# A change to a kernel

A Trainium2 kernel in Tile. Each change is traced through the code before it is run; then its result is given, and at the end why.

## The inputs

From the reference program:

~~~python
D_MODEL = 2048
BATCH = 1
SEQ = 256
DEPTH = 1
HEAD_DIM = 128
NSA_HEADS = 8
NSA_KV_HEADS = 2
SB_HEADS = 8
ROT_DIM = HEAD_DIM // 4
ROPE_THETA = 500000.0
CMP_LEN = 32
CMP_STRIDE = 16
SEL_LEN = 64
SEL_TOPN = 16
WINDOW = 512
FORCE_BONUS = 1000.0
QBLOCK = 128
SEL_QBLOCK = 32
MEM_LEN = 256
X_HEADS = 4
N_GROUPS = 4
EXPERTS_PER_GROUP = 8
N_EXPERTS = N_GROUPS * EXPERTS_PER_GROUP
D_EXPERT = 512
TOPK_IN_GROUP = 2
EPS = 1e-6
NSA_Q_W = NSA_HEADS * HEAD_DIM
NSA_KV_W = NSA_KV_HEADS * HEAD_DIM
SB_W = SB_HEADS * HEAD_DIM
X_W = X_HEADS * HEAD_DIM
IN_SIZES = (NSA_Q_W,) + (NSA_KV_W,) * 6 + (3 * NSA_HEADS, SB_W, SB_W, SB_W, D_MODEL, D_MODEL)
IN_WIDTH = sum(IN_SIZES)
kernel_name = "hybrid_nsa_stickbreak_hmoe_block"
~~~

The reference program's inputs, by name, type and shape:

~~~text
x: float32 [1, 256, 2048]
mem: float32 [1, 256, 2048]
positions: int32 [1, 256]
g_mix: float32 [1, 2048]
w_in: float32 [1, 2048, 9752]
cmp_pe_k: float32 [1, 32, 128]
cmp_w1_k: float32 [1, 4096, 128]
cmp_w2_k: float32 [1, 128, 128]
cmp_pe_v: float32 [1, 32, 128]
cmp_w1_v: float32 [1, 4096, 128]
cmp_w2_v: float32 [1, 128, 128]
w_br_nsa: float32 [1, 1024, 2048]
w_br_sb: float32 [1, 1024, 2048]
w_o: float32 [1, 2048, 2048]
g_cross: float32 [1, 2048]
g_mem: float32 [1, 2048]
w_cq: float32 [1, 2048, 512]
w_ck: float32 [1, 2048, 512]
w_cv: float32 [1, 2048, 512]
w_co: float32 [1, 512, 2048]
g_moe: float32 [1, 2048]
w_rg: float32 [1, 2048, 4]
b_rg: float32 [1, 4]
w_re: float32 [1, 2048, 32]
b_re: float32 [1, 32]
w_eg: float32 [1, 4, 8, 2048, 512]
w_eu: float32 [1, 4, 8, 2048, 512]
w_ed: float32 [1, 4, 8, 512, 2048]
g_final: float32 [2048]
~~~

## The kernel

This version passes the check below. Parts that the changes do not touch are left out, as marked.

~~~python
# ... lines 1 to 6 stand in the diff
import concourse.tile as tile
from concourse import mybir
from concourse._compat import with_exitstack
F32 = mybir.dt.float32
F32R = mybir.dt.float32r
BF = mybir.dt.bfloat16
I32 = mybir.dt.int32
AF = mybir.ActivationFunctionType
OP = mybir.AluOpType
AX = mybir.AxisListType
P = 128
D = 2048
T = 256
NEG = -1e30
EPS = 1e-6
SCALE = 128.0 ** -0.5
NE = 32
SL = 32
# ... lines 25 to 35 stand in the diff
        e = math.floor(math.log2(r)) - 5
        c = math.floor(r / 2.0 ** e) * 2.0 ** e
        parts.append(c)
        r -= c
    parts.append(r)
    return parts
_CST = {}
def _constants():
    p = np.arange(P)[:, None]
    c = np.arange(P)[None, :]
    parts = [
        ("ident", (p == c).astype(np.float32)),
        ("lneg", np.where(p >= c, -1.0, 0.0)),
        ("nones", np.full((P, P), -1.0)),
    ]
    parts.append(("vis", np.concatenate([(p >= 31).astype(np.float32), np.ones((P, 1))], 1)))
    parts.append(("iota", np.broadcast_to(np.arange(1, SL + 1), (P, SL))))
    inv = np.float32(500000.0) ** (-np.arange(16, dtype=np.float32) * np.float32(2.0 / 32))
    parts.append(("inv", np.broadcast_to(inv, (P, 16))))
    s = np.zeros((P, 32))
    s[np.arange(P), np.arange(P) % 32] = 1.0
    parts.append(("fold", s))
    parts.append(("desc", np.broadcast_to(64.0 - np.arange(8), (P, 8))))
    off = 0
    for n, a in parts:
        _CST[n] = (off, a.shape[1])
        off += a.shape[1]
    return np.ascontiguousarray(np.concatenate([a for _, a in parts], 1).astype(np.float32))
def _constants_bf():
    p = np.arange(P)[:, None]
    c = np.arange(P)[None, :]
    blk = np.arange(16)[None, :]
    parts = [p == c, np.where(c > p, NEG, 0.0), np.where(p >= c, NEG, 0.0), p < c, np.ones((P, P))]
    e, f = np.arange(8)[:, None], np.arange(8)[None, :]
    ahead = np.concatenate([f < e, f > e], 1).reshape(1, P)
    parts.append(np.broadcast_to(ahead, (P, P)))
    parts += [np.where((blk < 15) & (16 * blk + 31 <= p + i * P), 0.0, NEG) for i in range(2)]
    return np.ascontiguousarray(np.concatenate(parts, 1).astype(ml_dtypes.bfloat16))
_CST_ARRAY = _constants()
_CSTB_ARRAY = _constants_bf()
class Pump:
# ... lines 77 to 79 left out
    def add(self, gen, name=None):
        self.queue.append((gen, name))
    def now(self, gen, name=None):
        self.active.insert(0, (gen, name, True))
    def step(self):
        while self.queue and sum(not x[2] for x in self.active) < self.width:
            self.active.append((*self.queue.popleft(), False))
# ... lines 87 to 92 left out
    def until(self, *names):
        for _ in range(4000):
# ... lines 95 to 98 left out
    def wait(self, *names):
        while not all(n in self.done for n in names):
            yield
    def take(self, n=1):
        while self.banks < n:
            yield
        self.banks -= n
    def give(self, n=1):
        self.banks += n
@with_exitstack
def tile_block(ctx: ExitStack, tc: tile.TileContext, A, out, stop=None, dbg=None):
    nc = tc.nc
    mm = nc.tensor.matmul
    V, S = nc.vector, nc.scalar
    manual = ctx.enter_context(ExitStack())
    if MANUAL:
# ... lines 115 to 122 stand in the diff
    gap2 = ctx.enter_context(tc.tile_pool(name="gap2", bufs=1))
    gapr = ctx.enter_context(tc.tile_pool(name="gapr", bufs=1, side="right"))
    for pool, n in ((gap, 40), (gap2, 48), (gapr, 56)):
        pool.tile([P, n], F32, name="gap")
    att_stack, whl_stack = ExitStack(), ExitStack()
    att = att_stack.enter_context(tc.tile_pool(name="att", bufs=2))
    whl = whl_stack.enter_context(tc.tile_pool(name="whl", bufs=3, side="right"))
    pump = Pump(4)
    def a4(shape, dt, name):
        return big.tile(shape, dt, name=name, tag="a4")
    def wload(ap, pool=None):
        t = (pool or wpool).tile(list(ap.shape), F32, name="w", tag="w")
        nc.sync.dma_start(t, ap)
        return t
    def tap(name, ap):
        if dbg is not None and "d_" + name in dbg:
            nc.sync.dma_start(dbg["d_" + name], ap)
    def psum(tag, name="pt"):
        return ps.tile([P, 512], F32, name=name, tag=tag)
    def tok(i):
        return slice(i * P, (i + 1) * P)
    def split(hi, lo, src, scale=None):
        if scale is None:
            S.copy(hi, src)
            V.tensor_tensor(lo, src, hi.bitcast(F32), op=OP.subtract)
        else:
            S.activation(hi, src, AF.Copy, scale=scale)
            V.scalar_tensor_tensor(lo, src, scale, hi.bitcast(F32), op0=OP.mult, op1=OP.subtract)
    gains = cst.tile([P, 4, 16], F32, name="gains")
    ct = cst.tile([P, _CST_ARRAY.shape[1]], F32, name="ct")
    ctb = cst.tile([P, _CSTB_ARRAY.shape[1]], BF, name="ctb")
# ... lines 154 to 159 left out
    def load_small():
        nc.sync.dma_start(ct, A["cst"])
        nc.sync.dma_start(ctb, A["cstb"])
        nc.sync.dma_start(pos_i, A["pos"])
        nc.sync.dma_start(peT, A["peT"])
        nc.sync.dma_start(w2, A["w2"])
        nc.sync.dma_start(gw, A["w_g"])
        nc.sync.dma_start(wr, A["w_r"])
        nc.sync.dma_start(br, A["b_r"].to_broadcast([P, 36]))
    def C(n):
        o, w = _CST[n]
# ... lines 171 to 203 stand in the diff
    def k_steps(acc, q, L, last):
        for hh in range(2):
            wh, wl = next_half()
            hi, lo = L
            for jj in range(2):
                j = 2 * hh + jj
                for i in range(2):
                    mm(acc[i], hi[:, j, tok(i)], wh[:, jj], start=q + j == 0, stop=False)
                    mm(acc[i], hi[:, j, tok(i)], wl[:, jj], start=False, stop=False)
                    mm(acc[i], lo[:, j, tok(i)], wh[:, jj], start=False, stop=last and j == 3)
# ... lines 214 to 221 left out
    def slab(nq, L, finish, name, pre=None):
        if count[0] >= 2:
            pump.until(f"slab{count[0] - 2}")
        acc = [psum("acc", "acc") for _ in range(2)]
# ... lines 226 to 230 left out
    def rstd_of(ss, name, keep):
        v = sm.tile([P, 2], F32, name="rv")
        V.tensor_scalar(v, ss, 1.0 / D, EPS, op0=OP.mult, op1=OP.add)
        r = keep.tile([P, 2], F32, name=name)
        S.activation(r, v, AF.Sqrt)
        V.reciprocal(r, r)
        t = sm.tile([P, 2], F32, name="rt")
        V.tensor_tensor(t, r, r, op=OP.mult)
        V.tensor_tensor(t, t, v, op=OP.mult)
# ... lines 240 to 253 stand in the diff
        yield
        res[name] = rstd_of(s2, name, cst)
    R = {}
    identb, causb, strb, befb, oneb, aheadb = (ctb[:, x * P:x * P + P] for x in range(6))
    cmpb = ctb[:, 6 * P:].rearrange("p (i c) -> p i c", i=2)
# ... lines 259 to 271 stand in the diff
            V.scalar_tensor_tensor(ang, nrot, -float(c), ang, op0=OP.mult, op1=OP.add)
            yield
        V.tensor_scalar(ang, ang, 3.1415925, -3.1415925, op0=OP.min, op1=OP.max)
        S.activation(sinx[:, :, 16:32], ang, AF.Sin)
        V.tensor_scalar(sinx[:, :, 0:16], sinx[:, :, 16:32], -1.0, None, op0=OP.mult)
        S.activation(ang, ang, AF.Abs)
        V.tensor_scalar(ang, ang, -1.0, math.pi / 2, op0=OP.mult, op1=OP.add)
# ... lines 279 to 285 stand in the diff
        V.tensor_scalar(R["nrx"], R["rx"], -1.0, None, op0=OP.mult)
    def natural(acc, scale, n=512):
        nat = att.tile([P, 512], F32, name="nat")
        S.activation(nat[:, :n], acc, AF.Copy, scale=scale)
        return nat
    def rope(nat, i, nh):
        x = nat[:, :nh * P].rearrange("p (h d) -> p h d", h=nh)
# ... lines 293 to 300 left out
    def to_T(nat, n, dst, i):
        yield from pump.take()
        tp = psum("att", "tp")
        for x in range(n):
            nc.tensor.transpose(tp[:, tok(x)], nat[:, tok(x)], ident)
        yield
        V.tensor_copy(dst[:, :, tok(i)], tp[:, :n * P].rearrange("p (h t) -> p h t", h=n))
        pump.give()
    kvcT = a4([P, 4, T], F32, "kvcT")
    def fin_kvc(acc):
        yield from pump.wait("scales", "tables")
        for i in range(2):
            nat = natural(acc[i], R["rx"][:, i:i + 1])
            yield
            rope(nat, i, 2)
            yield
            yield from to_T(nat, 4, kvcT, i)
    kcT = cst.tile([P, 2, 16], F32, name="kcT")
    vc = cst.tile([16, 2, P], F32, name="vc")
    def compress():
        hid = []
        for b in range(2):
            xb = a4([P, 32, 32], F32, "xb")
# ... lines 324 to 366 left out
    def fin_kv(c):
        def fin(acc):
            yield from pump.wait("scales", "tables")
            for i in range(2):
                nat = natural(acc[i][:, :256], R["rx"][:, i:i + 1], 256)
# ... lines 372 to 379 left out
    def fin_T(dst, scale, roped):
        def fin(acc):
            for i in range(2):
                nat = natural(acc[i], R[scale][:, i:i + 1])
# ... lines 384 to 396 left out
    def head_gates():
        gs = a4([P, 16, 64], F32R, "gs")
# ... lines 399 to 407 left out
        gc = att.tile([64, T], F32, name="gc", bufs=1)
        S.copy(gc, gp[:64, :T])
        yield
        for i in range(2):
            mm(gp[:, 256 + 32 * i:288 + 32 * i], gc[:, tok(i)], C("fold")[:64], start=True, stop=True)
        yield
        for i in range(2):
            S.activation(gn[:, i], gp[:, 256 + 32 * i:280 + 32 * i], AF.Exp, scale=R["nrx"][:, i:i + 1])
        pump.give()
        V.tensor_scalar(gn, gn, 1.0, None, op0=OP.add)
        V.reciprocal(gn, gn)
    OA = [(a4([P, 4, T], F32R, "oh"), a4([P, 4, T], F32R, "ol")) for _ in range(2)]
    QN = [None, None]
    unit = {}
    def cmp_part(kv, i):
# ... lines 423 to 425 left out
        cp = psum("att", "cp")
        cv = cp[:, :64].rearrange("p (h c) -> p h c", h=4)
        for hh in range(4):
            mm(cv[:, hh], QN[kv][:, hh, tok(i)], kcT[:, kv], start=True, stop=False)
            mm(cv[:, hh], identb, cmpb[:, i], start=False, stop=True)
        yield
        m = sm.tile([P, 4], F32, name="cm")
        V.tensor_reduce(out=m, in_=cv, axis=AX.X, op=OP.max, negate=True)
        pc = sm.tile([P, 4, 16], F32, name="pc")
        V.tensor_tensor(pc, cv, m[:, :, None].to_broadcast([P, 4, 16]), op=OP.add)
        pump.give()
        S.activation(pc, pc, AF.Exp)
        yield
        den = sm.tile([P, 4], F32, name="cden")
        V.tensor_reduce(out=den, in_=pc, axis=AX.X, op=OP.add)
        V.reciprocal(den, den)
        gsel = gn[:, i].rearrange("p (h b) -> p h b", b=3)[:, h0:h0 + 4, 0]
        V.scalar_tensor_tensor(den, den, C("vis")[:, i:i + 1], gsel, op0=OP.mult, op1=OP.mult)
        V.tensor_tensor(pc, pc, den[:, :, None].to_broadcast([P, 4, 16]), op=OP.mult)
        yield
        yield from pump.take()
        pct = psum("att", "pct")
# ... lines 448 to 454 stand in the diff
    def sel_head(kv, i, hh):
        n, nb, h = (i + 1) * P, 2 * (i + 1), kv * 4 + hh
        qT = QN[kv]
        yield from pump.wait(f"q{kv}", "kv0", "kv1", "head_gates")
        if hh == 0:
            yield from pump.wait(("pv", kv - 1, i) if kv else "compress")
            unit[kv, i, "PT"] = att.tile([P, nb, 4, P], F32, name=f"PT{i}", tag=f"PT{i}", bufs=1)
        PT = unit[kv, i, "PT"]
        yield from pump.take()
        sp = psum("att", "sp")
        sv = sp[:, :2 * n].rearrange("p (b s) -> p b s", b=2)
        mm(sv, qT[:, hh, tok(i)], kswT[:, kv:4:2, :n], start=True, stop=False)
        mm(sv[:, :, i * P:], identb, causb[:, None, :].to_broadcast([P, 2, P]), start=False, stop=True)
        yield
        m = sm.tile([P, 2], F32, name="m")
        V.tensor_reduce(out=m, in_=sv, axis=AX.X, op=OP.max, negate=True)
        pn = att.tile([P, 2, T], F32, name="pn", bufs=3)
        den = sm.tile([P, 2], F32, name="den")
        for b in range(2):
            S.activation(pn[:, b, :n], sv[:, b], AF.Exp, bias=m[:, b:b + 1], accum_out=den[:, b:b + 1])
# ... lines 475 to 482 left out
        tp = psum("att", "tp")
        for x in range(nb):
            b, j = divmod(x, i + 1)
            nc.tensor.transpose(tp[:, tok(x)], pn[:, b, tok(j)], ident)
        yield
        S.copy(PT[:, :, hh], tp[:, :nb * P].rearrange("p (x t) -> p x t", x=nb))
        pump.give()
    def pv_part(kv, i):
        nb = 2 * (i + 1)
        yield from pump.wait(("cmp", kv, i), *((kv, i, hh) for hh in range(4)))
        yield from pump.take()
        PT = unit[kv, i, "PT"]
        o = psum("att", "o")
# ... lines 496 to 511 left out
    def sb_pair(g, pr):
# ... lines 513 to 517 left out
        if pr == 0:
            OB[g] = (a4([P, 4, T], F32R, "oh"), a4([P, 4, T], F32R, "ol"))
        Z, AT = [], []
        for x in range(2):
            hh = 2 * pr + x
            z = psum("att", "z")
            mm(z[:, 0:T], kT[:, hh, 0:P], qT[:, hh], start=True, stop=True, skip_group_check=True)
            mm(z[:, 0:P], identb, strb, start=False, stop=True, skip_group_check=True)
            mm(z[:, T:T + P], kT[:, hh, P:T], qT[:, hh, P:T], start=False, stop=True, skip_group_check=True)
            mm(z[:, T:T + P], identb, strb, start=False, stop=True, skip_group_check=True)
            Z.append(z)
        yield
        E = att.tile([P, 2, 384], F32, name="sbe", bufs=1)
        for x in range(2):
            S.activation(E[:, x], Z[x][:, :384], AF.Abs)
        yield
        S.activation(E, E, AF.Exp, scale=-1.0)
        yield
        S.activation(E, E, AF.Ln, bias=1.0)
# ... lines 537 to 544 left out
        for x in range(2):
            AT.append(att.tile([P, 384], F32, name="sba", tag="sba"))
            S.activation(AT[x], Z[x][:, :384], AF.Exp)
# ... lines 548 to 550 left out
        o = psum("att", "o")
        ov = o.rearrange("p (h t) -> p h t", h=2)
        for x in range(2):
            hh = 2 * pr + x
            mm(ov[:, x], v[:, 0, tok(hh)], AT[x][:, :T], start=True, stop=False, skip_group_check=True)
            mm(ov[:, x, P:], v[:, 1, tok(hh)], AT[x][:, T:], start=False, stop=True, skip_group_check=True)
        yield
        oh, ol = OB[g]
# ... lines 559 to 568 stand in the diff
            k = 4 * q + j
            split(L[q][0][:, j], L[q][1][:, j], t[:, j], gains[:, gi, k:k + 1])
            yield
    nc.sync.dma_start(gains, A["gains"])
    warm = sm.tile([P, 2], F32, name="rv")
    nc.gpsimd.memset(warm, 0.0)
    S.activation(warm, warm, AF.Square)
    zt = a4([P, 512], BF, "zt")
    nc.gpsimd.memset(zt, 0.0)
# ... lines 578 to 592 stand in the diff
        split(w0[n][0][:, jj], w0[n][1][:, jj], raw[0][:, j])
    halves[0], halves[1] = w0
    st["split"] = 2
    def x_rest():
        for q in range(1, 4):
            yield from xT_split(xt[q], q, 0, XL)
    first = [psum("acc", "acc") for _ in range(2)], [psum("att", "acc") for _ in range(2)]
    pump.banks -= 2
    pump.now(x_rest(), "x_rest")
    for q in every:
        while len(XL) <= q:
            pump.step()
        if q == 2:
# ... lines 606 to 612 stand in the diff
    evacuate(first[0], fin_kvc, "kvc")
    evacuate(first[1], fin_kv(0), "kv0")
    pump.add(compress(), "compress")
    pump.add(head_gates(), "head_gates")
    slab(4, XL, fin_kv(1), "kv1")
    for kv in range(2):
        QN[kv] = a4([P, 4, T], F32, "qT")
        slab(4, XL, fin_T(QN[kv], "rxs", True), f"q{kv}")
        add_nsa(kv)
    for g in range(2):
        KQV[g] = (a4([P, 4, T], F32, "kT"), a4([P, 4, T], F32, "qT"), a4([P, 2, 512], F32, "v"))
        slab(4, XL, fin_T(KQV[g][0], "rx", False), f"sk{g}")
        slab(4, XL, fin_T(KQV[g][1], "rxs", False), f"sq{g}")
        slab(4, XL, fin_nat(KQV[g][2], "rx"), f"sv{g}")
        for pr in range(2):
            pump.add(sb_pair(g, pr), ("sb", g, pr))
    def fin_gate(dst):
        def fin(acc):
            for i in range(2):
                S.activation(dst[:, i], acc[i], AF.Sigmoid, scale=R["rx"][:, i:i + 1])
# ... lines 633 to 635 left out
    for s in every:
        GA.append(a4([P, 2, 512], F32, "ga"))
# ... lines 638 to 645 left out
    for s in every:
# ... lines 647 to 649 left out
    def fin_yb(s, gb):
        def fin(acc):
            mh, ml = a4([P, 4, T], F32R, "mh"), a4([P, 4, T], F32R, "ml")
            ML.append((mh, ml))
            for i in range(2):
# ... lines 655 to 658 left out
                tp = psum("att", "tp")
# ... lines 660 to 666 left out
    for s in every:
        gb = a4([P, 2, 512], F32, "gb")
# ... lines 669 to 672 left out
    def squares(xr, ss, s, acc):
        for i in range(2):
            S.activation(acc[i], xr[:, i], AF.Square, accum_out=ss[:, i, s:s + 1])
    def turn(xr, pr):
        tp = psum("att", "tp").rearrange("p (a t) -> p a t", a=2)
        for a in range(2):
            for i in range(2):
                nc.tensor.transpose(tp[:, a, tok(i)], xr[:, i, tok(2 * pr + a)], ident)
        return tp
    def fin_o(s, xr):
        def fin(acc):
# ... lines 684 to 686 left out
            ch, cl = a4([P, 4, T], F32R, "ch"), a4([P, 4, T], F32R, "cl")
            for pr in range(2):
                yield from pump.take()
                tp = turn(xr, pr)
                yield
                for a in range(2):
                    j = 2 * pr + a
                    split(ch[:, j], cl[:, j], tp[:, a], gains[:, 1, 4 * s + j:4 * s + j + 1])
                pump.give()
            CL.append((ch, cl))
# ... lines 697 to 699 left out
    for s in every:
        xr = a4([P, 2, 512], F32, "x1")
        nc.gpsimd.dma_start(xr, A["x_slab"][s])
        X1.append(xr)
        slab(4, ML, fin_o(s, xr), f"o{s}", pre=pre_o if s == 0 else None)
# ... lines 705 to 719 stand in the diff
        yield
        r1 = rstd_of(s2, "r1", cst)
        R["r1s"] = cst.tile([P, 2], F32, name="r1s")
        V.tensor_scalar(R["r1s"], r1, SCALE, None, op0=OP.mult)
    def fin_cq(acc):
        yield from x_scale()
        yield from fin_T(qcT, "r1s", False)(acc)
    def fin_ck(acc):
        yield from pump.wait("mem")
        yield from fin_T(kmT, "rm", False)(acc)
    pump.add(mem_T(), "mem")
# ... lines 731 to 736 stand in the diff
        sp = psum("att", "sp").rearrange("p (i s) -> p i s", i=2)
        for i in range(2):
            mm(sp[:, i], qcT[:, hh, tok(i)], kmT[:, hh], start=True, stop=True)
        yield
        m = sm.tile([P, 2], F32, name="m")
        V.tensor_reduce(out=m, in_=sp, axis=AX.X, op=OP.max, negate=True)
        pn = att.tile([P, 2, T], F32, name="pn", bufs=3)
        den = sm.tile([P, 2], F32, name="den")
        for i in range(2):
            S.activation(pn[:, i], sp[:, i], AF.Exp, bias=m[:, i:i + 1], accum_out=den[:, i:i + 1])
# ... lines 747 to 753 left out
        tp = psum("att", "tp").rearrange("p (j t) -> p j t", j=2)
        for j in range(2):
            for i in range(2):
                nc.tensor.transpose(tp[:, j, tok(i)], pn[:, i, tok(j)], ident)
        yield
        if hh == 0:
            unit["x"] = att.tile([P, 4, 2, T], F32, name="PT1", tag="PT1", bufs=1)
        pT = unit["x"][:, hh]
        V.tensor_copy(pT, tp)
        pump.give()
        yield from pump.wait("cv")
        yield from pump.take()
        o = psum("att", "o")
        for j in range(2):
            mm(o[:, :T], vm[:, j, tok(hh)], pT[:, j], start=j == 0, stop=j == 1)
        yield
        split(OC[0][:, hh], OC[1][:, hh], o[:, :T])
        pump.give()
    pump.width = 3
    for hh in range(4):
        pump.add(cross(hh), ("x", hh))
    slab(4, MX, fin_nat(vm, "rm"), "cv")
    pump.until(*(("x", hh) for hh in range(4)))
    ss2 = cst.tile([P, 2, 4], F32, name="ss2")
    whole, parts = [slice(0, 512)], [slice(0, 256), slice(256, 512)]
    s2 = sm.tile([P, 2], F32, name="s2")
    V.tensor_scalar(s2, OC[0][:, 3, 0:2].bitcast(F32), 0.0, None, op0=OP.is_gt)
    S.activation(s2, s2, AF.Sqrt)
    pump.banks -= 1
    lp = psum("att", "lp")
    X2 = X1
    NT = []
    def logits(s):
        for j in range(4):
            k = 4 * s + j
            for i in range(2):
                mm(lp[:, i * 36:i * 36 + 36], NT[s][:, j, tok(i)], wr[:, k], start=k + i == 0, stop=k == 15,
                   skip_group_check=True)
    def fin_co(s):
        xr = X2[s]
        def fin(acc):
# ... lines 795 to 800 left out
            NT.append(a4([P, 4, T], F32, "nt"))
# ... lines 802 to 809 left out
                                gains[:, 3, 4 * s + 2 * pr:4 * s + 2 * pr + 2, None].to_broadcast([P, 2, T]), op=OP.mult)
            pump.give(2)
            if s < 3:
                squares(xr, ss2, s, acc)
            if s != 2:
# ... lines 815 to 828 stand in the diff
    s2 = sm.tile([P, 2], F32, name="s2")
    V.tensor_reduce(out=s2, in_=ss2, axis=AX.X, op=OP.add)
    r2 = rstd_of(s2, "r2", cst)
    def r_(shape, name):
        return rt.tile(shape, F32, name=name)
    def bc(ap, axis, shape):
        return ap.unsqueeze(axis).to_broadcast(shape)
# ... lines 836 to 838 left out
    wp = psum("acc", "wp")
    mm(wp[:36, :72], lg[:, 0], lg.rearrange("p i e -> p (i e)"), start=True, stop=True)
    for _ in range(WARM):
# ... lines 842 to 844 left out
        V.tensor_reduce(out=m, in_=src, axis=AX.X, op=OP.max)
        q = r_([P, 2, n], name + "q")
        V.tensor_tensor(q, src, bc(m, 2, [P, 2, n]), op=OP.is_equal)
        dsc = bc(C("desc")[:, :n], 1, [P, 2, n])
        V.tensor_tensor(q, q, dsc, op=OP.mult)
        f = r_([P, 2], name + "f")
        V.tensor_reduce(out=f, in_=q, axis=AX.X, op=OP.max)
        V.tensor_tensor(q, dsc, bc(f, 2, [P, 2, n]), op=OP.is_equal)
# ... lines 853 to 858 left out
    V.tensor_reduce(out=ein, in_=ein4.rearrange("p i g e -> p i e g"), axis=AX.X, op=OP.add)
    cmp = a4([P, 2, 8, 16], F32, "gs")
    for h, op in enumerate((OP.is_ge, OP.is_gt)):
# ... lines 862 to 864 left out
    V.tensor_reduce(out=place, in_=cmp, axis=AX.X, op=OP.add)
    sel = rt.tile([P, 2, 4, 8], BF, name="sel")
# ... lines 867 to 875 left out
    for _ in range(2):
        mm(wp, identb, ctb[:, :512], start=True, stop=True)
    slot = r_([P, 2, 32], "slot")
# ... lines 879 to 882 left out
    count_i = rt.tile([P, 32], I32, name="count_i")
    def combine():
        eg = r_([P, 2, 4], "eg")
        V.tensor_tensor(eg, lg[:, :, 0:4], bc(gm, 2, [P, 2, 4]), op=OP.subtract)
        S.activation(eg, eg, AF.Exp)
        pg = r_([P, 2], "pg")
        V.tensor_reduce(out=pg, in_=eg, axis=AX.X, op=OP.add)
        o1, o2, m1, w2e = r_([P, 2, 8], "o1"), r_([P, 2, 8], "o2"), r_([P, 2], "m1"), r_([P, 2], "w2e")
        V.tensor_scalar(o1, place, 0.0, None, op0=OP.is_equal)
        V.tensor_reduce(out=m1, in_=ein, axis=AX.X, op=OP.max)
        V.tensor_scalar(o2, place, 1.0, None, op0=OP.is_equal)
        V.tensor_tensor(ein, ein, o2, op=OP.mult)
        V.tensor_reduce(out=w2e, in_=ein, axis=AX.X, op=OP.add)
        V.tensor_tensor(w2e, w2e, m1, op=OP.subtract)
        S.activation(w2e, w2e, AF.Exp)
        w1e = r_([P, 2], "w1e")
        V.scalar_tensor_tensor(w1e, w2e, 1.0, pg, op0=OP.add, op1=OP.mult)
        V.reciprocal(w1e, w1e)
        V.tensor_tensor(w2e, w2e, w1e, op=OP.mult)
        V.tensor_tensor(o1, o1, bc(w1e, 2, [P, 2, 8]), op=OP.mult)
        V.tensor_tensor(o2, o2, bc(w2e, 2, [P, 2, 8]), op=OP.mult)
        V.tensor_tensor(o1, o1, o2, op=OP.add)
        V.tensor_tensor(comb4, bc(o1, 2, [P, 2, 4, 8]), og4, op=OP.mult)
        rk = psum("acc", "rk")
        for i in range(2):
            mm(rk[:, 64:96], oneb, sel[:, i], start=i == 0, stop=i == 1)
        V.tensor_copy(count_i, rk[:, 64:96])
        most = r_([P, 1], "most")
        V.tensor_reduce(out=most, in_=rk[:, 64:96], axis=AX.X, op=OP.max)
        V.tensor_copy(most_i, most)
    if stop == "front":
        combine()
        for s in every:
            nc.sync.dma_start(dbg["x2"][:, :, s], X2[s])
# ... lines 917 to 931 stand in the diff
        loaded[0] += 1
        if n in early:
            return early[n]
        if n in LATER:
# ... lines 936 to 945 stand in the diff
            XT[g] = ([], mo.tile([P, 2, 4, SL], F32, name="pg_", bufs=1))
            for i in range(2):
                for e in range(4):
                    V.tensor_scalar(XT[g][1][:, i, e], C("iota"), slot[:, i, 4 * g + e:4 * g + e + 1],
                                    r2[:, i:i + 1], op0=OP.is_equal, op1=OP.mult)
        L, pg_ = XT[g]
        if u % 2 == 0:
            L.append(a4([P, 8, P], F32, "xt"))
        gp = psum("att", "gx").rearrange("p (a t) -> p a t", a=4)
        for a in range(4):
            for i in range(2):
                mm(gp[:, a], X2[u][:, i, tok(a)], pg_[:, i].rearrange("p e s -> p (e s)"), start=i == 0, stop=i == 1)
        V.tensor_tensor(L[u // 2][:, 4 * (u % 2):4 * (u % 2) + 4], gp,
                        gains[:, 3, 4 * u:4 * u + 4, None].to_broadcast([P, 4, P]), op=OP.mult)
    def scatter(g, pT, ds, s, c):
        if len(YS) == s:
            YS.append(a4([P, 2, 512], F32, "y"))
        for i in range(2):
            yp = psum("att", "yp")[:, c]
            for x in range(2):
                mm(yp, pT[:, i], ds[:, x], start=x == 0, stop=x == 1)
            V.tensor_tensor(YS[s][:, i, c], (X2 if g == 0 else YS)[s][:, i, c], yp, op=OP.add)
# ... lines 968 to 971 left out
    def final_gains():
        rows = [a4([1, 1024], F32, "gs") for _ in range(2)]
        for h in range(2):
            nc.gpsimd.dma_start(rows[h], A["g_final"][:, h * 1024:(h + 1) * 1024])
        for h in range(2):
            GF.append(a4([P, 2, 512], F32, "gf"))
            for x in range(2):
                gp = psum("att", "gp")
                mm(gp, C("nones")[0:1], rows[h][:, x * 512:(x + 1) * 512], start=True, stop=True)
                S.activation(GF[h][:, x], gp, AF.Copy, scale=-1.0)
        YG.extend(a4([P, 2, 512], F32, "yg") for _ in every)
    def measure(s, c):
        col = 4 if c.start else s
        for i in range(2):
            junk = psum("att", "junk")
            S.activation(junk[:, c], YS[s][:, i, c], AF.Square, accum_out=ss3[:, i, col:col + 1])
        for i in range(2):
            nc.gpsimd.tensor_tensor(YG[s][:, i, c], YS[s][:, i, c], GF[s // 2][:, s % 2, c], op=OP.mult)
    def placing(g):
        pcm = mo.tile([P, 2, 4, SL], F32, name="pcm", bufs=1)
# ... lines 992 to 996 left out
        tq = psum("att", "tq")
        for i in range(2):
            nc.tensor.transpose(tq[:, tok(i)], pcm[:, i].rearrange("p e s -> p (e s)"), ident)
        pT = mo.tile([P, 2, P], F32R, name="pT")
        V.tensor_scalar(pT.rearrange("p a b -> p (a b)"), tq[:, :T], 0.0, None, op0=OP.is_gt)
        cw = mo.tile([P, 1], F32, name="cw")
        V.tensor_reduce(out=cw, in_=tq[:, :T], axis=AX.X, op=OP.add)
        return pT, cw
    pend = deque()
    for g in range(NG):
        last = g == NG - 1
        if g == NG - 2:
            final_gains()
        H = []
        for y in range(2):
            gu = psum("acc", "gu")
# ... lines 1013 to 1024 stand in the diff
            if y == 0:
                gs2 = a4([P, 2, 512], F32, "gs")
            gs = gs2[:, y]
            S.copy(gs, gu)
            if y == 0:
# ... lines 1030 to 1032 left out
            tp = psum("att", "tp").rearrange("p (f e a s) -> p f e a s", f=4, e=2, a=2)
            for f in range(4):
                nc.tensor.transpose(tp[:, f].rearrange("p e a s -> p (e a s)"), gs[:, tok(f)], ident)
            h = mo.tile([P, 4, 2, SL], F32, name="h", bufs=3)
            S.activation(h, tp[:, :, :, 0], AF.Silu)
            V.tensor_tensor(h, h, tp[:, :, :, 1], op=OP.mult)
            H.append(h)
        if last:
# ... lines 1041 to 1047 stand in the diff
                    mm(dd[SL * e:SL * e + SL], H[e // 2][:, f, e % 2], wd[e](f), start=f == 0, stop=f == 3)
            if not last and c.start == 0:
                gather_unit(g + 1, s)
            ds = a4([P, 2, 512], F32R, "ds")[:, :, c]
            split(ds[:, 0], ds[:, 1], dd, cw)
            pend.append((g, pT, ds, s, c))
            if s:
                scatter(*pend.popleft())
    scatter(*pend.popleft())
    manual.close()
    full = nc.values_load(most_i[0:1, 0:1], min_val=0, max_val=T)
    with tc.If(full > SL):
        over = mo.tile([P, 2, 32], F32, name="over")
        V.tensor_scalar(over, slot, float(SL), None, op0=OP.is_gt)
        V.tensor_tensor(over, over, comb, op=OP.mult)
        dg = mo.tile([P, 2, P], F32, name="pT")
        tmp = mo.tile([P, 2], F32, name="co")
        for i in range(2):
            V.tensor_scalar(dg[:, i], ident, r2[:, i:i + 1], None, op0=OP.mult)
        XA = []
        for q in range(4):
            xt = a4([P, 4, T], F32, "xt")
            for j in range(4):
                gp = psum("att", "gx")
                for i in range(2):
# ... lines 1073 to 1109 stand in the diff
        S.activation(tmp, ss3[:, :, 4], AF.Sqrt)
    s2 = sm.tile([P, 2], F32, name="s2")
    V.tensor_reduce(out=s2, in_=ss3, axis=AX.X, op=OP.add)
    r3 = rstd_of(s2, "r3", rt)
    for s in every:
        V.tensor_scalar(YG[s][:, 0], YG[s][:, 0], r3[:, 0:1], None, op0=OP.mult)
        S.activation(YG[s][:, 1], YG[s][:, 1], AF.Copy, scale=r3[:, 1:2])
        nc.sync.dma_start(out[:, :, s * 512:(s + 1) * 512].rearrange("i p c -> p i c"), YG[s])
_IN_ORDER = [1024, 1536, 0, 512, 2048, 3608, 2584, 4632, 4120, 3096, 5144] + [5656 + 512 * s for s in range(8)]
def layout(inputs):
    f = {k: np.asarray(v) for k, v in inputs.items()}
    cc = np.ascontiguousarray
    def slabs(w, cols):
# ... lines 1123 to 1153 stand in the diff
    return A
def kernel(**inputs):
# ... lines 1156 to 1162 stand in the diff
    with tile.TileContext(nc) as tc:
        tile_block(tc, A, out)
    r = _run(nc, [{"in_" + n: a for n, a in arrays.items()}], core_ids=[0])
    return r.results[0]["out"].reshape(1, T, D)
~~~

## The check

Each version is built for the chip and then run in the instruction-level simulator with its race detector on. The run must end, and the outputs must be finite and agree with the reference within bounds. A version can fail by a data race, a semaphore race, a deadlock, NaN or inf, wrong values, a read of memory that it has not written, or a refusal by the build. The simulator fills memory that was never written with NaN and refuses most reads of bytes that still belong to an earlier tile. Tile gives a tile its slot at its first write; tiles of one tag take their slots in the order in which the code first writes them, while other ready work may be reordered; a deadlock over slots is found when the kernel is built.

## Change 1, to the kernel above

~~~diff
--- before.py
+++ after.py
@@ -1,6 +1,7 @@
 import math
 from collections import deque
 from contextlib import ExitStack
+from functools import partial
 import ml_dtypes
 import numpy as np
 import concourse.bass as bass
@@ -25,11 +26,9 @@
 NG = NE // 4
 TWO_PI_PARTS = 6
 MANUAL = False
-LENT = 4
-EXTRA = 0
 WARM = 9
 WARM0 = 9
-LATER = (17, 19, 21)
+LATER = (9,)
 def _pi_parts():
     r, parts = 2.0 * math.pi, []
     for _ in range(TWO_PI_PARTS - 1):
@@ -115,8 +114,8 @@
         manual.enter_context(tc.manual_schedule())
     cst = ctx.enter_context(tc.tile_pool(name="cst", bufs=1))
     gap = ctx.enter_context(tc.tile_pool(name="gap", bufs=1))
-    big = ctx.enter_context(tc.tile_pool(name="big", bufs=20))
-    wpool = ctx.enter_context(tc.tile_pool(name="wpool", bufs=6))
+    big = ctx.enter_context(tc.tile_pool(name="big", bufs=21))
+    wpool = ctx.enter_context(tc.tile_pool(name="wpool", bufs=4))
     ps = ctx.enter_context(tc.tile_pool(name="ps", bufs=4, space=bass.MemoryType.PSUM))
     sm = ctx.enter_context(tc.tile_pool(name="sm", bufs=4))
     rt = ctx.enter_context(tc.tile_pool(name="rt", bufs=1))
@@ -171,33 +170,26 @@
         return ct[:, o:o + w]
     ident = C("ident")
     every = range(4)
-    order = [A["w_in"][s, q] for q in every for s in range(2)]
-    order += [A["w_in"][s, q] for s in (4, 2, 3, 5, 6, 7, 8, 9, 10, 11, 12, 13, 14) for q in every]
-    order += [A["w_bra"][s, q] for s in every for q in range(2)]
-    for s in every:
-        order += [A["w_in"][15 + s, q] for q in every] + [A["w_brb"][s, q] for q in range(2)]
-    order += [A["w_o"][s, q] for s in every for q in every]
-    for n in ("w_cq", "w_ck", "w_cv"):
-        order += [A[n][q] for q in every]
-    order += [A["w_co"][s] for s in every]
+    nchunks = 2 * A["dense"].shape[0]
     st = {"used": 0, "split": 0}
     halves, raw = {}, {}
     def split_next():
         n = st["split"]
-        if n >= 2 * len(order):
+        if n >= 2 * nchunks:
             return
         st["split"] += 1
         c, hh = divmod(n, 2)
-        if c not in raw:
-            raw[c] = wload(order[c])
+        if c // 2 not in raw:
+            raw[c // 2] = wload(A["dense"][c // 2])
         wh = whl.tile([P, 2, 512], F32R, name="wh")
         wl = whl.tile([P, 2, 512], F32R, name="wl")
-        split(wh, wl, raw[c][:, 2 * hh:2 * hh + 2])
+        j = 4 * (c % 2) + 2 * hh
+        split(wh, wl, raw[c // 2][:, j:j + 2])
         halves[n] = (wh, wl)
     def next_half():
         n = st["used"]
         st["used"] += 1
-        while st["split"] <= n + 2 and st["split"] < 2 * len(order):
+        while st["split"] <= n + 2 and st["split"] < 2 * nchunks:
             split_next()
         return halves.pop(n)
     count = [0]
@@ -240,14 +232,14 @@
         V.tensor_scalar(t, t, -0.5, 1.5, op0=OP.mult, op1=OP.add)
         V.tensor_tensor(r, r, t, op=OP.mult)
         return r
-    def row_stats(tiles, name, res, key):
+    def row_stats(name, res, key):
         ss = sm.tile([P, 2, 2], F32, name="ss")
+        rows = wload(A[key])
+        yield
         for h in range(2):
-            tiles.append(wload(A[key][h]))
-            yield
-            for i in range(2):
-                junk = att.tile([P, 1024], BF, name="junk", bufs=1)
-                S.activation(junk, tiles[h][:, i], AF.Square, accum_out=ss[:, i, h:h + 1])
+            for i in range(2):
+                junk = att.tile([P, 1024], BF, name="junk", tag="nat")
+                S.activation(junk, rows[:, h, i], AF.Square, accum_out=ss[:, i, h:h + 1])
                 yield
         s2 = sm.tile([P, 2], F32, name="s2")
         V.tensor_reduce(out=s2, in_=ss, axis=AX.X, op=OP.add)
@@ -259,13 +251,13 @@
     cosx = cst.tile([P, 2, 32], F32, name="cosx")
     sinx = cst.tile([P, 2, 32], F32, name="sinx")
     def tables():
-        pos_f = sm.tile([P, 2], F32, name="pos_f")
+        pos_f = sm.tile([P, 2], F32, name="pos_f", bufs=1)
         V.tensor_copy(pos_f, pos_i)
-        ang = sm.tile([P, 2, 16], F32, name="ang")
+        ang = sm.tile([P, 2, 16], F32, name="ang", bufs=1)
         for i in range(2):
             V.tensor_scalar(ang[:, i], C("inv"), pos_f[:, i:i + 1], None, op0=OP.mult)
         yield
-        nrot = sm.tile([P, 2, 16], F32, name="nrot")
+        nrot = sm.tile([P, 2, 16], F32, name="nrot", bufs=1)
         V.tensor_scalar(nrot, ang, 1.0 / (2.0 * math.pi), None, op0=OP.mult)
         V.tensor_scalar(nrot, nrot, 12582912.0, 12582912.0, op0=OP.add, op1=OP.subtract)
         for c in _pi_parts():
@@ -279,7 +271,7 @@
         S.activation(cosx[:, :, 0:16], ang, AF.Sin)
         V.tensor_copy(cosx[:, :, 16:32], cosx[:, :, 0:16])
     def scales():
-        yield from row_stats(R["x_rows"], "rx", R, "x_nat")
+        yield from row_stats("rx", R, "x_nat")
         R["rxs"] = cst.tile([P, 2], F32, name="rxs")
         V.tensor_scalar(R["rxs"], R["rx"], SCALE, None, op0=OP.mult)
         R["nrx"] = cst.tile([P, 2], F32, name="nrx")
@@ -448,7 +440,7 @@
         for hh in range(4):
             nc.tensor.transpose(pct[:16, tok(hh)], pc[:, hh], ident)
         yield
-        pcT = att.tile([16, 512], F32, name="pcT")
+        pcT = att.tile([16, 512], F32, name="pcT", bufs=1)
         V.tensor_copy(pcT, pct[:16])
         pump.give()
         unit[kv, i, "pcT"] = pcT
@@ -559,10 +551,6 @@
         split(oh[:, 2 * pr:2 * pr + 2], ol[:, 2 * pr:2 * pr + 2], ov)
         pump.give()
     XL = []
-    def xT_tile(key, q):
-        t = wpool.tile([P, 4, T], F32, name="w", tag="w")
-        nc.sync.dma_start(t, A[key][q])
-        return t
     def xT_split(t, q, gi, L):
         L.append((a4([P, 4, T], F32R, "xhi"), a4([P, 4, T], F32R, "xlo")))
         for j in range(4):
@@ -578,15 +566,13 @@
     wp = psum("acc", "wp")
     for _ in range(WARM0):
         mm(wp, zt[:, :P], zt, start=True, stop=True)
-    xt = [wpool.tile([P, 4, T], F32, name="w", tag="w")]
-    raw[0] = wpool.tile([P, 4, 512], F32, name="w", tag="w")
-    for a, b, c in ((0, 0, 2), (1, 0, 1), (1, 1, 2), (0, 2, 4), (1, 2, 4)):
-        nc.sync.dma_start((raw[0] if a else xt[0])[:, b:c], (order[0] if a else A["xT"][0])[:, b:c])
-    for q in range(4):
-        if q:
-            xt.append(xT_tile("xT", q))
-            raw[2 * q] = wload(order[2 * q])
-        raw[2 * q + 1] = wload(order[2 * q + 1])
+    xt = [a4([P, 4, T], F32, "xt") for _ in every]
+    raw[0] = wpool.tile([P, 8, 512], F32, name="w", tag="w")
+    for a, b, c in ((0, 0, 2), (1, 0, 1), (1, 1, 2), (0, 2, 4), (1, 2, 4), (1, 4, 8)):
+        nc.sync.dma_start((raw[0] if a else xt[0])[:, b:c], (A["dense"] if a else A["xT"])[0][:, b:c])
+    for q in range(1, 4):
+        nc.sync.dma_start(xt[q], A["xT"][q])
+        raw[q] = wload(A["dense"][q])
     w0 = [(whl.tile([P, 2, 512], F32R, name="wh"), whl.tile([P, 2, 512], F32R, name="wl")) for _ in range(2)]
     for j, _ in enumerate(xT_split(xt[0], 0, 0, XL)):
         n, jj = divmod(j, 2)
@@ -606,7 +592,6 @@
             load_small()
             pump.now(tables(), "tables")
         if q == 1:
-            R["x_rows"] = []
             pump.now(scales(), "scales")
         for acc in first:
             k_steps(acc, q, XL[q], q == 3)
@@ -705,15 +690,11 @@
     MX, kmT, vm = [], a4([P, 4, T], F32, "kmT"), a4([P, 2, 512], F32, "vm")
     qcT = a4([P, 4, T], F32, "qcT")
     def mem_T():
-        nxt = xT_tile("memT", 0)
+        mt = wload(A["memT"])
         for q in range(4):
-            cur = nxt
-            if q < 3:
-                nxt = xT_tile("memT", q + 1)
-            yield from xT_split(cur, q, 2, MX)
+            yield from xT_split(mt[:, q], q, 2, MX)
             pump.done.add(f"mx{q}")
-        R["m_rows"] = []
-        yield from row_stats(R["m_rows"], "rm", R, "mem_nat")
+        yield from row_stats("rm", R, "mem_nat")
     def x_scale():
         s2 = sm.tile([P, 2], F32, name="s2")
         V.tensor_reduce(out=s2, in_=ss1, axis=AX.X, op=OP.add)
@@ -731,6 +712,14 @@
     slab(4, CL, fin_cq, "cq", pre=lambda q: pump.until(f"o{q}"))
     slab(4, MX, fin_ck, "ck", pre=lambda q: pump.until(f"mx{q}"))
     OC = (a4([P, 4, T], F32R, "oh"), a4([P, 4, T], F32R, "ol"))
+    early = {}
+    def lent(ap):
+        wt = [[a4([P, 2, 512], F32, "wa") for _ in range(2)] for _ in range(2)]
+        for a in range(2):
+            for h in range(2):
+                nc.sync.dma_start(wt[a][h], ap[:, a, 2 * h:2 * h + 2])
+        return lambda a, j: wt[a][j // 2][:, j % 2]
+    early[6] = lent(A["w_gu"][0, 3])
     def cross(hh):
         yield from pump.wait("cq", "ck")
         yield from pump.take()
@@ -815,14 +804,9 @@
                 yield
                 logits(s)
         return fin
-    early = {}
-    def lent(ap):
-        wt = [a4([P, 2, 512], F32, "wa") for _ in range(2)]
-        for h in range(2):
-            nc.sync.dma_start(wt[h], ap[:, 2 * h:2 * h + 2])
-        return lambda j: wt[j // 2][:, j % 2]
-    for n in range(16 - LENT, 16):
-        early[n] = lent(A[("w_eg", "w_eu")[n % 2]][n // 2 % 2, n // 4])
+    att_stack.close()
+    wleft = ctx.enter_context(tc.tile_pool(name="wleft", bufs=2))
+    early[7] = lent(A["w_gu"][1, 3])
     for s in every:
         slab(1, [OC], fin_co(s), f"co{s}")
     pump.until(*(f"co{s}" for s in every))
@@ -917,15 +901,12 @@
         nc.sync.dma_start(dbg["lg"], lg)
         nc.sync.dma_start(dbg["comb"], comb)
         nc.sync.dma_start(dbg["slot"], slot)
-        att_stack.close()
         whl_stack.close()
         return
-    att_stack.close()
     whl_stack.close()
-    wleft = ctx.enter_context(tc.tile_pool(name="wleft", bufs=4))
-    mo = ctx.enter_context(tc.tile_pool(name="mo", bufs=2))
-    wright = ctx.enter_context(tc.tile_pool(name="wright", bufs=3, side="right"))
-    slots = [wpool] * 6 + [wleft] * 4 + [wright] * 3 + [None] * EXTRA
+    wright = ctx.enter_context(tc.tile_pool(name="wright", bufs=1, side="right"))
+    mo = ctx.enter_context(tc.tile_pool(name="mo", bufs=2, side="right"))
+    slots = [wpool] * 2 + [wleft] * 2 + [wpool] * 2 + [wright]
     loaded, taken = [0], [0]
     def wnext(ap):
         n = loaded[0]
@@ -936,10 +917,8 @@
             return lent(ap)
         p = slots[taken[0] % len(slots)]
         taken[0] += 1
-        if p is None:
-            return lent(ap)
         t = wload(ap, p)
-        return lambda j: t[:, j]
+        return lambda a, j: t[:, a, j]
     XT, YS = {}, []
     def gather_unit(g, u):
         if u == 0:
@@ -1013,12 +992,12 @@
             for q in every:
                 if g == 0 and y == 0:
                     gather_unit(0, q)
-                w = [wnext(A[key][4 * g + 2 * y + x, q]) for x in range(2) for key in ("w_eg", "w_eu")]
+                w = [wnext(A["w_gu"][4 * g + 2 * y + x, q]) for x in range(2)]
                 for j in range(4):
                     k = 4 * q + j
                     for b in range(4):
                         e = 2 * y + b // 2
-                        mm(gu[SL * b:SL * b + SL], XT[g][0][k // 8][:, k % 8, SL * e:SL * e + SL], w[b](j),
+                        mm(gu[SL * b:SL * b + SL], XT[g][0][k // 8][:, k % 8, SL * e:SL * e + SL], w[b // 2](b % 2, j),
                            start=k == 0, stop=k == 15)
                 if pend:
                     scatter(*pend.popleft())
@@ -1041,7 +1020,12 @@
             V.tensor_scalar(ss3[:, 0, 0:1], H[1][:, 0, 0, 0:1], 0.0, None, op0=OP.is_gt)
             S.activation(ss3[:, 1, 0:1], ss3[:, 0, 0:1], AF.Sqrt)
         for s, c in ((s, c) for s in every for c in (parts if last and s == 3 else whole)):
-            wd = [wnext(A["w_ed"][4 * g + e, s][:, :, c]) for e in range(4)]
+            if last and s == 3:
+                wl4 = wnext(A["w_dl"][c.start // 256])
+                wd = [partial(wl4, e) for e in range(4)]
+            else:
+                w2e = [wnext(A["w_dn"][2 * g + y, s]) for y in range(2)]
+                wd = [partial(w2e[e // 2], e % 2) for e in range(4)]
             dd = psum("acc", "dd")[:, c]
             for f in range(4):
                 for e in range(4):
@@ -1073,37 +1057,43 @@
                     mm(gp[:, tok(i)], X2[q][:, i, tok(j)], dg[:, i], start=True, stop=True)
                 S.activation(xt[:, j], gp[:, :T], AF.Copy, scale=gains[:, 3, 4 * q + j:4 * q + j + 1])
             XA.append(xt)
-        with tc.For_i(0, NE, 1) as e:
-            here = nc.values_load(count_i[0:1, bass.ds(e, 1)], min_val=0, max_val=T)
-            with tc.If(here > SL):
-                co = mo.tile([P, 2], F32, name="co")
-                for i in range(2):
-                    V.tensor_copy(co[:, i:i + 1], over[:, i, bass.ds(e, 1)])
-                gu = [psum("acc", "gu") for _ in range(4)]
-                for q in range(4):
-                    for b, key in enumerate(("w_eg", "w_eu")):
+        pairs = count_i.rearrange("p (z x) -> p z x", x=2)
+        over2 = over.rearrange("p i (z x) -> p i z x", x=2)
+        gu2 = A["w_gu"].rearrange("(z x) q p k j c -> z x q p (k j) c", x=2)
+        dn2 = A["w_dn"].rearrange("z s p x f c -> z x s p f c")
+        with tc.For_i(0, NE // 2, 1) as z:
+            for x in range(2):
+                here = nc.values_load(pairs[0:1, bass.ds(z, 1), x], min_val=0, max_val=T)
+                with tc.If(here > SL):
+                    co = mo.tile([P, 2], F32, name="co")
+                    for i in range(2):
+                        V.tensor_copy(co[:, i:i + 1], over2[:, i, bass.ds(z, 1), x])
+                    gu = [psum("acc", "gu") for _ in range(4)]
+                    for q in range(4):
+                        w = wpool.tile([P, 8, 512], F32, name="w", tag="w")
+                        nc.sync.dma_start(w, gu2[bass.ds(z, 1), x, q].rearrange("o p j c -> (o p) j c"))
+                        for b in range(2):
+                            for j in range(4):
+                                for i in range(2):
+                                    mm(gu[2 * b + i], XA[q][:, j, tok(i)], w[:, 4 * b + j],
+                                       start=q + j == 0, stop=q + j == 6)
+                    GS, HT = a4([P, 2, 512], F32, "gs"), a4([P, 2, 512], F32, "ds")
+                    for i in range(2):
+                        gs = GS[:, i]
+                        S.activation(gs, gu[i], AF.Silu)
+                        V.scalar_tensor_tensor(gs, gu[2 + i], co[:, i:i + 1], gs, op0=OP.mult, op1=OP.mult)
+                        tp = psum("att", "tp")
+                        for f in range(4):
+                            nc.tensor.transpose(tp[:, tok(f)], gs[:, tok(f)], ident)
+                        V.tensor_copy(HT[:, i], tp)
+                    for s in every:
                         w = wpool.tile([P, 4, 512], F32, name="w", tag="w")
-                        nc.sync.dma_start(w, A[key][bass.ds(e, 1), q].rearrange("o p j c -> (o p) j c"))
-                        for j in range(4):
-                            for i in range(2):
-                                mm(gu[2 * b + i], XA[q][:, j, tok(i)], w[:, j], start=q + j == 0, stop=q + j == 6)
-                GS, HT = a4([P, 2, 512], F32, "gs"), a4([P, 2, 512], F32, "ds")
-                for i in range(2):
-                    gs = GS[:, i]
-                    S.activation(gs, gu[i], AF.Silu)
-                    V.scalar_tensor_tensor(gs, gu[2 + i], co[:, i:i + 1], gs, op0=OP.mult, op1=OP.mult)
-                    tp = psum("att", "tp")
-                    for f in range(4):
-                        nc.tensor.transpose(tp[:, tok(f)], gs[:, tok(f)], ident)
-                    V.tensor_copy(HT[:, i], tp)
-                for s in every:
-                    w = wpool.tile([P, 4, 512], F32, name="w", tag="w")
-                    nc.sync.dma_start(w, A["w_ed"][bass.ds(e, 1), s].rearrange("o p f c -> (o p) f c"))
-                    for i in range(2):
-                        yp = psum("att", "yp")
-                        for f in range(4):
-                            mm(yp, HT[:, i, tok(f)], w[:, f], start=f == 0, stop=f == 3)
-                        V.tensor_tensor(YS[s][:, i], YS[s][:, i], yp, op=OP.add)
+                        nc.sync.dma_start(w, dn2[bass.ds(z, 1), x, s].rearrange("o p f c -> (o p) f c"))
+                        for i in range(2):
+                            yp = psum("att", "yp")
+                            for f in range(4):
+                                mm(yp, HT[:, i, tok(f)], w[:, f], start=f == 0, stop=f == 3)
+                            V.tensor_tensor(YS[s][:, i], YS[s][:, i], yp, op=OP.add)
         for s in every:
             for c in parts if s == 3 else whole:
                 measure(s, c)
@@ -1123,31 +1113,40 @@
         k = w.shape[0] // 512
         return np.stack([cc(w[:, c:c + 512].reshape(k, 4, P, 512).transpose(0, 2, 1, 3)) for c in cols])
     def halves(x):
-        return cc(x.reshape(2, P, 2, 1024).transpose(2, 1, 0, 3))
+        return cc(x.reshape(2, P, 2, 1024).transpose(1, 2, 0, 3))
     def tr(x):
         return cc(x.T.reshape(4, 4, P, T).transpose(0, 2, 1, 3))
     x, mem, w_in = f["x"][0], f["mem"][0], f["w_in"][0]
     every = range(0, D, 512)
+    w_in, w_bra, w_brb, w_o = (slabs(w, c) for w, c in (
+        (w_in, _IN_ORDER), (f["w_br_nsa"][0], every), (f["w_br_sb"][0], every), (f["w_o"][0], every)))
+    cq, ck, cv = (slabs(f[n][0], [0])[0] for n in ("w_cq", "w_ck", "w_cv"))
+    co = slabs(f["w_co"][0], every)
+    order = [w_in[s, q] for q in range(4) for s in range(2)]
+    order += [w_in[s, q] for s in (4, 2, 3, 5, 6, 7, 8, 9, 10, 11, 12, 13, 14) for q in range(4)]
+    order += [w_bra[s, q] for s in range(4) for q in range(2)]
+    for s in range(4):
+        order += [w_in[15 + s, q] for q in range(4)] + [w_brb[s, q] for q in range(2)]
+    order += [w[s, q] for w in (w_o,) for s in range(4) for q in range(4)]
+    order += [w[q] for w in (cq, ck, cv) for q in range(4)] + [co[s, 0] for s in range(4)]
+    dense = np.stack([np.concatenate(order[n:n + 2], 1) for n in range(0, len(order), 2)])
+    eg, eu, ed = f["w_eg"][0].reshape(NE, D, 512), f["w_eu"][0].reshape(NE, D, 512), f["w_ed"][0].reshape(NE, 512, D)
     A = {
-        "xT": tr(x), "memT": tr(mem), "x_nat": halves(x), "mem_nat": halves(mem),
+        "xT": tr(x), "memT": cc(tr(mem).transpose(1, 0, 2, 3)), "x_nat": halves(x), "mem_nat": halves(mem),
         "x_slab": cc(x.reshape(2, P, 4, 512).transpose(2, 1, 0, 3)),
         "pos": cc(f["positions"].reshape(2, P).T.astype(np.int32)),
         "gains": cc(np.stack([f[n][0].reshape(16, P).T for n in ("g_mix", "g_cross", "g_mem", "g_moe")], 1)),
-        "w_in": slabs(w_in, _IN_ORDER),
-        "w_g": cc(w_in[:, 2560:2584].reshape(16, P, 24).transpose(1, 0, 2)),
+        "dense": dense,
+        "w_g": cc(f["w_in"][0][:, 2560:2584].reshape(16, P, 24).transpose(1, 0, 2)),
         "peT": cc(np.stack([f["cmp_pe_k"][0].T, f["cmp_pe_v"][0].T], 1)),
         "w1": cc(np.stack([f[n][0].reshape(2, 16, P, P).transpose(0, 2, 1, 3)
                            for n in ("cmp_w1_k", "cmp_w1_v")])),
         "w2": cc(np.stack([f["cmp_w2_k"][0], f["cmp_w2_v"][0]], 1)),
-        "w_bra": slabs(f["w_br_nsa"][0], every), "w_brb": slabs(f["w_br_sb"][0], every),
-        "w_o": slabs(f["w_o"][0], every),
-        "w_cq": slabs(f["w_cq"][0], [0])[0], "w_ck": slabs(f["w_ck"][0], [0])[0], "w_cv": slabs(f["w_cv"][0], [0])[0],
-        "w_co": slabs(f["w_co"][0], every)[:, 0],
         "w_r": cc(np.concatenate([f["w_rg"][0], f["w_re"][0]], 1).reshape(16, P, 36).transpose(1, 0, 2)),
         "b_r": cc(np.concatenate([f["b_rg"][0], f["b_re"][0]])[None]),
-        "w_eg": cc(f["w_eg"][0].reshape(NE, 4, 4, P, 512).transpose(0, 1, 3, 2, 4)),
-        "w_eu": cc(f["w_eu"][0].reshape(NE, 4, 4, P, 512).transpose(0, 1, 3, 2, 4)),
-        "w_ed": cc(f["w_ed"][0].reshape(NE, 4, P, 4, 512).transpose(0, 3, 2, 1, 4)),
+        "w_gu": cc(np.stack([eg, eu], 1).reshape(NE, 2, 4, 4, P, 512).transpose(0, 2, 4, 1, 3, 5)),
+        "w_dn": cc(ed.reshape(NE // 2, 2, 4, P, 4, 512).transpose(0, 4, 3, 1, 2, 5)),
+        "w_dl": cc(ed[NE - 4:, :, 1536:].reshape(4, 4, P, 2, 256).transpose(3, 2, 0, 1, 4)),
         "g_final": cc(f["g_final"][None]),
         "cst": _CST_ARRAY, "cstb": _CSTB_ARRAY,
     }
@@ -1156,7 +1155,7 @@
     import concourse.bacc as _bacc
     from concourse.bass_utils import run_bass_kernel_spmd as _run
     arrays = layout(inputs)
-    nc = _bacc.Bacc("TRN2", target_bir_lowering=False, num_devices=1)
+    nc = _bacc.Bacc("TRN2", target_bir_lowering=False, num_devices=1, dynamic_dma_scratch_size=2048)
     A = {n: nc.dram_tensor("in_" + n, a.shape, mybir.dt.from_np(a.dtype), kind="ExternalInput").ap()
          for n, a in arrays.items()}
     out = nc.dram_tensor("out", (2, P, D), F32, kind="ExternalOutput").ap()
~~~

### Trace

1. Hunks in order.
- Imports `partial`; `LENT`, `EXTRA` go; `LATER = (9,)`.
- `big` 20→21 slots; `wpool` 6→4 slots, tag "w" grows to 16 KiB.
- `split_next` reads `A["dense"][c // 2]` as [P,8,512].
- `row_stats` loads one [P,2,2,1024] tile; `junk` joins tag "nat".
- `pos_f`, `ang`, `nrot`, `pcT` get bufs=1.
- `xT_tile` goes; `xt` becomes four a4 tiles; `raw[0..3]` are loaded up front.
- `mem_T` loads one [P,4,4,T] tile.
- `early[6]`, `early[7]` use four a4 tiles each; `att` closes before the co slabs and `wleft` (2) opens there.
- `wright` (1) and `mo` on the right; 7 `slots`.
- Expert matmuls index `w_gu`, `w_dn`, `w_dl`; the overflow loop runs 16 × 2.
- Layout changes; DMA scratch 2048.

2. Dense indexing. The layout's `order` repeats the removed list: 76 + 8 + 8 + 16 + 12 + 4 = 124 chunks, so 62 pairs and `nchunks` = 124. n=0 gives pair 0, j=0. n=3 gives c=1, hh=1, j=6, rows 6:8. n=247 gives c=123, pair 61, j=6. Concatenation on axis 1 puts chunk c at rows 4(c%2) onward, which matches. `w_in` is rebound, and `w_g` now reads `f["w_in"][0]`, so it keeps the raw matrix.

3. First loads. The triples write `xt[0][:, 0:2]`, `[2:4]` and `raw[0]` rows 0:1, 1:2, 2:4, 4:8. All eight rows are written before halves 2 and 3 read rows 4:8.

4. Can tag "w" deadlock with 4 slots? `raw[0..3]` fill all four. At q=1 `scales` loads `rows`, which needs `raw[0]` free. Its readers are splits 0..3. At q=0 `next_half` n=0 splits half 2 and n=1 splits half 3, so all are written earlier in the code and depend only on matmuls of q=0. `raw[4]` (half 16, split when n=14, in q=3) can take `raw[1]`'s slot, whose splits 4..7 feed q=1. `raw[5]` can take `raw[2]`'s slot, `raw[6]` `raw[3]`'s; both go early. The `rows` Squares wait only on their DMA and a "nat" slot, and `fin_kvc` writes `nat` only after `pump.wait("scales", "tables")`. No cycle at the start.

5. `mem_T` holds one slot for `mt` until its 16 splits are done, and these need 8 a4 tiles for `MX`. The dense stream keeps at least two slots, and it needs at most two at a time (lookahead of two halves). Its `junk` tiles share the tag with `nat` of `fin_cq`; each `junk` has no reader, and each `nat` is freed by transposes. `fin_ck` waits for "mem" before writing `nat`. The ring closes.

6. Can tag a4 run out with 21 slots? Start: `zt` 1, `xt` 4, `XL` 8, `kvcT` and `gs`, `xb` later; `xt[q]` frees after its split. At `early[6]`: `X1` 4, `MX` 8, `kmT`, `vm`, `qcT`, `OC` 2 make 17, plus 4 is 21. `CL` is consumed by the cq slab, whose matmuls precede. `OC` and `vm` are first written after the `wa` tiles, and the total of 21 still fits. Tiles made in omitted lines could add to this; none is printed. At `early[7]`: `X2` 4, `OC` 2, `wa` 8, `NT` 4 make 18. In the expert phase: `X2` 4, `XT` 2+2, `wa` 8, `gs2` 1 make 17; `LATER` n=9 takes 4 more after `early[6]`, `early[7]` were read at y=0, q=3. The last groups hold `YS` 4, `YG` 4, `GF` 2, `XT` up to 4, `gs`, `ds`, with no lent tiles, as before.

7. Does closing `att` early strand a user? `pump.until(("x", hh))` completes all `cross` work first. The printed part of `fin_co` uses `a4`, `squares` and `logits`; its lines 795–800 and 802–809 are left out. `whl` is still open for `next_half` in the co slabs and closes afterwards. Left pools release in stack order: `att` last opened, then `wleft` replaces it.

8. Which loads do `early` keys match? With two `wnext` calls per q, y=0 gives n = 2q + x. n=6 is q=3, x=0, `w_gu[0, 3]`; n=7 is `w_gu[1, 3]`. Both agree. n=9 is y=1, q=0, x=1, and `lent(ap)` uses its own `ap`. `lent` writes `wt[a][h]` from `ap[:, a, 2h:2h+2]` and reads `wt[a][j // 2][:, j % 2]`, consistent.

9. Gate/up order. Old `w[b]`: expert b//2, key b%2. New `w[b // 2](b % 2, j)`: the same. `w_gu` axes after the transpose are (e, q, p, k, j, c), so `t[:, a, j]` is kind a, row block j. In the overflow loop `(k j)` gives `w[:, 4 * b + j]`, matching.

10. Down weights. `w_dn` is (z, s, p, x, f, c); z = 2g + y, x = e % 2 gives expert 4g + e. `partial(w2e[e // 2], e % 2)(f)` is `t[:, x, f]`, 512 wide. `w_dl`: `ed[28:, :, 1536:]` as (e, f, p, h, c) goes to (h, p, e, f, c); `c.start // 256` is 0 or 1, width 256 equals `dd[:, c]`. NG−1 = 7 covers experts 28..31. `whole` applies to every other case. The local name `w2e` in `combine` is separate from this list.

11. Slot cycle `wpool, wpool, wleft, wleft, wpool, wpool, wright`. At most two tiles are needed together, consecutive in the cycle; `wright` (1 slot) recurs only every seventh load, after its readers were issued. No tile waits on a later matmul.

12. Space per partition. `big` 21 × 4 = 84 KiB, `wpool` 64 KiB, `whl` 2 tags × 3 × 4 = 24 KiB: 172 KiB, against 80 + 48 + 24 = 152 before, a rise of 20 KiB. The Trainium skill, "SBUF — State Buffer", gives 224 KiB less a 16 KiB descriptor scratch; 2048 bytes returns 14 KiB. `junk` frees 2 KiB, `pcT` 2 KiB, the `sm` tiles about 0.8 KiB: 18.8 KiB back, net growth about 1.2 KiB. Printed `att`: nat 4, gc 1, PT0 4, PT1 8, pn 6, pcT 2, sbe 3, sba 3 = 31 KiB. That leaves 222 − 203 = 19 KiB for `cst`, `sm`, `rt` and omitted tiles; the byte total cannot be formed. `wleft` at 32 KiB replaces `att` of at least 31. Later `wright` 16 KiB plus `mo` (pg_ 1, pcm 1, pT 2, h 3, over 0.5, about 8 KiB) replace `whl`'s 24 KiB. Both are tight.

13. Is 2048 bytes of scratch enough? The GpSimd DMAs are `xr` (128 runs of 4 KiB, contiguous per partition) and `g_final` rows. The Trainium skill, "Debugging Trainium Hangs", names overflow of the carveout for complex patterns and gives no threshold for a smaller ring. These transfers are few and simple.

14. Overflow loop. `pairs[0:1, ds(z,1), x]` is expert 2z + x of `count_i`, written in `combine`; `over2` likewise. `dn2[z, x, s]` has one run of 2048 elements per partition. Each `If` is scheduled whole; it takes 4 "acc" banks as before. `stop=q + j == 6` holds only at q=3, j=3.

15. Weighing. No index, unwritten read or slot cycle appears in the printed lines. The remaining risks are a space refusal (step 12), then an a4 deadlock at exactly 21 (step 6). The riskiest new access is `early[6]`'s four `wa` tiles, closed by `bufs=21`. The forecast is a pass.

Verdict before the run: it passes the check (chance of passing: 66 in 100).

### Result

The version deadlocked.

~~~text
DeadlockException: Deadlock detected!
Tile gs_9276 (needed by I-9170, BassTileLoopBlock from kernel.py::1064) is waiting for a slot of tag 'a4' of pool 'big' (bufs=21); only 18 of that tag's slots are held (by gf_8293, gf_8300, x1_4356, x1_4512, x1_4672, x1_4832, xt_9102, xt_9119, xt_9136, xt_9153, y_6312, y_6356, y_6399, y_6429, yg_8307, yg_8308, yg_8309, yg_8310), but this control-flow block can't start until as many are free as its body uses.
If the tiles on a line above must be live at the same time, raise bufs= for their tag or give some of them another tag.
  line 1162, in kernel: with tile.TileContext(nc) as tc:
~~~

## Trying a fix

The message says that the loop block at line 1064 cannot start: 18 of the 21 'a4' slots are held, and the block must find as many free as its body uses. The 18 are `YS` 4, `YG` 4, `GF` 2, `X2` 4 and `XA` 4. The changed line `for x in range(2):` unrolls the `If` twice in one body, so `GS, HT = a4(...), a4(...)` makes four tiles where the old loop made two. Old: 18 + 2 = 20 slots of 20. New: 18 + 4 = 22 against 21. A repair has to give both halves of the pair one `gs` and one `ds`. Making and writing them before the loop does this. `bufs=22` would cost 4 KiB of a tight partition, and one loop over experts would lose the paired layout.

~~~diff
--- before.py
+++ after.py
@@ -1062,4 +1062,7 @@
         gu2 = A["w_gu"].rearrange("(z x) q p k j c -> z x q p (k j) c", x=2)
         dn2 = A["w_dn"].rearrange("z s p x f c -> z x s p f c")
+        GS, HT = a4([P, 2, 512], F32, "gs"), a4([P, 2, 512], F32, "ds")
+        nc.gpsimd.memset(GS, 0.0)
+        nc.gpsimd.memset(HT, 0.0)
         with tc.For_i(0, NE // 2, 1) as z:
             for x in range(2):
@@ -1078,5 +1081,4 @@
                                     mm(gu[2 * b + i], XA[q][:, j, tok(i)], w[:, 4 * b + j],
                                        start=q + j == 0, stop=q + j == 6)
-                    GS, HT = a4([P, 2, 512], F32, "gs"), a4([P, 2, 512], F32, "ds")
                     for i in range(2):
                         gs = GS[:, i]
~~~

The loop body now makes no a4 tile. `GS` and `HT` get their slots at the memsets before it, so the tag holds 18 + 2 = 20 of 21, with no added bytes. Both are rewritten inside each `If` before being read, as `YS` is already updated there. Tag "co" now has two tiles in the body for two slots, but `tmp` is first written after the loop. The remaining risk is a space refusal or a wrong value that the deadlock hid. Chance of passing: 80 in 100.

The patched version passed the check.

The run confirms that the block starts once the body makes no a4 tile; the patched version was not run on a chip. The patch cures the fault. It gives up a separate `GS`, `HT` pair for each half and adds two memsets, while the paired layout and `bufs=21` stay. No run tested the shared tiles without the memsets, so their need is not proven. The try's sentence "A repair has to give both halves of the pair one `gs` and one `ds`" is too strict: by the count, sharing only one of the two gives 18 + 3 = 21 slots, and `bufs=22` also meets the count; neither was run.

## Why change 1 failed

The rule comes from the message and the counts: while tiles of a tag that its body does not use stay live across it, as `X2`, `YG` and `GF` do here, a control-flow block cannot start until as many of that tag's slots are free as its body allocates tiles. Tiles that stay live across the loop are not free for it. Before the change the body used two a4 tiles and exactly two slots were left. The refusal comes at build time; it concerns Tile's slot allocation and no hardware rule.

On a chip. The build stops while the instructions are being ordered, so no program exists and nothing reaches a chip.

The trace in hindsight. Step 14 visited the loop and said "Each `If` is scheduled whole; it takes 4 "acc" banks as before." It looked at one `If` and never counted a4 tiles in the body of the enclosing `For_i`, which holds two unrolled copies. Step 6 counted a4 at the start, at `early[6]`, at `early[7]` and in the expert groups, but never at loop entry. Its count for the last groups also leaves out the four tiles of `X2`, which the overflow branch still reads. Step 15 feared an a4 deadlock at `early[6]`, the wrong place; the patched version keeps those lines. Its claim that no slot cycle appears in the printed lines is false if it is taken to rule out a slot deadlock: the 18 live tiles and the body's four are all in printed lines. Its forecast of a pass is false too. The message does not name "acc", and the patched version passes with its `gu` tiles unchanged. Step 14 is right that `stop=q + j == 6` holds only at q=3, j=3.

To carry over. When a change adds tiles to the body of a control-flow block, as a Python `range` loop inside `tc.For_i` does, keeps more tiles live across the block, or lowers `bufs`, count for each tag the tiles live across the block plus all tiles the unrolled body allocates, and compare the sum with `bufs`. Where no tile of the tag lives across the loop, a body may allocate more tiles than `bufs`: from four "att" slots, the body takes ten tiles in the kernel before the change and twenty in the patched version.
